# A change to a kernel

A Trainium2 kernel in raw Bass. Each change is traced through the code before it is run; then its result is given, and at the end why.

## The inputs

From the reference program:

~~~python
D_MODEL = 1024
BATCH = 1
SEQ = 512
DEPTH = 2
N_Q_HEADS = 8
N_KV_HEADS = 2
HEAD_DIM = 64
Q_GROUP = N_Q_HEADS // N_KV_HEADS
WINDOW = 128
BLOCK = 128
ROPE_THETA = 500000.0
ROT_DIM = HEAD_DIM // 4
ATTN_WIDTH = N_Q_HEADS * HEAD_DIM
KV_WIDTH = N_KV_HEADS * HEAD_DIM
NEG_INF = -1e30
CONV_WIDTH = D_MODEL // 2
CONV_K = 3
SSM_WIDTH = D_MODEL // 2
SSM_GROUP = 16
SSM_GROUPS = SSM_WIDTH // SSM_GROUP
SSM_STATE = 64
DT_MIN = 1e-3
DT_MAX = 1e-1
N_BRANCH = 3
GATE_WIDTH = N_BRANCH * D_MODEL
FFN_HIDDEN = -(-8 * D_MODEL // (3 * 256)) * 256
NORM_EPS = 1e-6
IN_SIZES = (ATTN_WIDTH, KV_WIDTH, KV_WIDTH, CONV_WIDTH, CONV_WIDTH, CONV_WIDTH, SSM_WIDTH, GATE_WIDTH)
IN_COLS = sum(IN_SIZES)
IN_SPLITS = tuple(int(v) for v in np.cumsum(IN_SIZES)[:-1])
DEPTH_2 = 1
V_DIM = 2 * HEAD_DIM
N_HEADS = D_MODEL // V_DIM
D_QK = 2 * N_HEADS * HEAD_DIM
D_V = N_HEADS * V_DIM
D_CONV = D_MODEL
CONV_WIDTH_2 = 31
D_FF = 4 * D_MODEL
N_BRANCH_2 = 2
N_MOD = 6
Q_BLOCK = 128
def setup_inputs(seed=0):
    out = dict(first_inputs(seed))
    for name, value in second_inputs(seed + 1).items():
        if name != "x":
            out[name + "_2"] = value
    return out
def setup_inputs(seed=0):
    import zlib
    import numpy as np
    out = dict(_drawn_inputs(seed))
    spreads = {}
    factors = {'ssm_a_re': 200.0,
     'lambda_q2_2': 8.0,
     'lambda_k2_2': 8.0,
     'b_gate': 4.754,
     'attn_sinks': 3.469,
     'ssm_a_im': 40.224,
     'ssm_b_re': 55.024,
     'ssm_b_im': 55.296,
     'ssm_c_re': 56.288,
     'ssm_c_im': 55.144,
     'ssm_log_dt': 44.096}
    for name, (base, spread) in spreads.items():
        noise = np.random.default_rng([zlib.crc32(name.encode()), seed]).standard_normal(out[name].shape)
        drawn = base * np.exp(spread * noise) if base else spread * noise
        out[name] = __import__('jax').numpy.asarray(drawn.astype(out[name].dtype))
    for name, factor in factors.items():
        out[name] = (out[name] * factor).astype(out[name].dtype)
    return out
~~~

## The kernel

This version passes the check below. Parts that the changes do not touch are left out, as marked.

~~~python
import concourse.bass as bass
from concourse import mybir
from contextlib import ExitStack, contextmanager
import itertools
import math
F32 = mybir.dt.float32
F32R = mybir.dt.float32r
ALU = mybir.AluOpType
ACT = mybir.ActivationFunctionType
AX = mybir.AxisListType
P = 128
T = 512
NB = T // P
D = 1024
KD = D // P
# ... lines 16 to 29 left out
ADA_W = 512
ADA_BLOCKS = 6 * 1024 // ADA_W
# ... lines 32 to 83 left out
def build(nc, d):
    with ExitStack() as top:
# ... lines 86 to 113 left out
        ps = top.enter_context(nc.psum_tensor("ps", [P, 8, T], F32))
# ... lines 115 to 153 left out
        before = [0]
# ... lines 155 to 206 left out
        def dve_add_squares(dve, steps, sq, before=0, turn=0):
# ... lines 208 to 212 left out
        def pe_sum(pe, sq, bank, sem_in=None, value=0, n_sq=1):
# ... lines 214 to 220 left out
        def dve_mean(dve, bank, turn, c_mean, width=NB, div=D):
# ... lines 222 to 287 left out
        def keep_busy(pe, u, out, n):
            s, turn = place(u, 0)
            pe.wait_ge(lo_done[s], turn + 1)
            for _ in range(n):
                pe.matmul(out, w_hi[:, s, 0:P], w_hi[:, s, 0:T], start=True, stop=True)
# ... lines 293 to 396 left out
        x_renewed = sem("x_renewed")
        h_scaled = sem("h_scaled")
# ... lines 399 to 415 left out
        ada_used = sem("ada_used")
# ... lines 417 to 451 left out
        def mixer1(l, loaded, rounded, following):
# ... lines 453 to 455 left out
            with ExitStack() as st:
# ... lines 457 to 506 left out
                with nc.Block(no_gpsimd_drain=True) as block:
# ... lines 508 to 558 left out
                    def _(pe):
# ... lines 560 to 651 left out
                        for gi, (name, p) in enumerate(G1):
# ... lines 653 to 685 left out
                            if l == 0 and gi == 2:
                                keep_busy(pe, START1[gi], outs[0], 11)
# ... lines 688 to 1252 left out
        def ffn1_first(l, loaded, rounded, following):
# ... lines 1254 to 1268 left out
            with ExitStack() as st:
# ... lines 1270 to 1275 left out
                ada_sums = sb(st, "ada_sums", [P, ADA_BLOCKS * ADA_W])
                c_col = sb(st, "c_col", [P, 3, 8])
                b_ada = sb(st, "b_ada", [P, 4 * ADA_BLOCKS])
# ... lines 1279 to 1281 left out
                with nc.Block(no_gpsimd_drain=True) as block:
                    @block.sync
                    def _(sp):
# ... lines 1285 to 1298 left out
                        def load_ada(block, buf):
                            if not (isinstance(block, int) and block < 2):
                                sp.wait_ge(ada_used, block - 1)
# ... lines 1302 to 1307 left out
                        sp.dma_start(c_col[:, 0, :], d["par2"][:, P2["c"][0]:P2["c"][1]]).then_inc(ada_par, 16)
                        sp.dma_start(b_ada[:, :], d["par2"][:, P2["b_ada"][0]:P2["b_ada"][1]]).then_inc(ada_par, 16)
                        load_chunk(1, ups, 0, 0, 0, ada_at=2)
                        load_ada(1, 1)
                        load_chunk(2, ups + per, 0, 2, 0)
                        with sp.Fori(0, n_rounds) as i:
                            for n in range(2):
                                load_chunk(2 * i + (peeled + n), first_u + n * per, i * turns, 2 * i + (peeled + n), (peeled + n) % 2)
                        load_chunk(last - 1, last_u - per, 0, last - 1, (last - 1) % 2)
                        for n in range(ups):
                            if n == 2:
                                load_ada(last, last % 2)
                            load_up(last, last_u + n, 0, n)
                        load_ada(last + 1, (last + 1) % 2)
                        for n in range(4):
                            load_down(last - 1 + n % 2, last_u + ups + n, 0, n // 2)
                        for n in range(SLOTS):
                            load_unit(sp, total + n, following(n))
                    @block.gpsimd
                    def _(pool):
                        for n in range(rounded, first_u):
                            if n == SLOTS:
                                pool_rsqrt(pool, 0)
                            rest_unit(pool, n)
                        with pool.Fori(0, n_rounds) as i:
                            for n in range(2 * per):
                                rest_unit(pool, first_u + n, i * turns)
                        for n in range(last_u - per, total + AHEAD):
                            rest_unit(pool, n)
                    @block.tensor
                    def _(pe):
                        h = [(h_hi[:, i, :], h_lo[:, i, :]) for i in range(KD)]
                        def go_up(c, u, turn0, i):
                            b = 2 * (i // 2)
                            if i % 2 == 0 and not (isinstance(c, int) and c == 0):
                                pe.wait_ge(up_free if i else gt_free, c)
                            k = i % 2
                            def ready(kt):
                                if isinstance(c, int) and c == 0 and i < 2 and 4 * k + kt in rest:
                                    pe.wait_ge(h_lo_done, rest.index(4 * k + kt) + 1)
                                if isinstance(c, int) and c == 1 and i < 2:
                                    pe.wait_ge(h_lo_done, len(rest) + 4 * k + kt + 1)
                            def between():
                                if isinstance(c, int) and c == 0 and i == 1:
                                    pe_spread(pe, rstd, SPREAD_BANK, rstd_done, 0)
                            multiply_unit(pe, u, [ps[:, b, :], ps[:, b + 1, :]], h[4 * k:4 * k + 4], k == 0, k == 1, turn0,
                                          ready=ready, between=between)
                        def go_down(c, u, turn0, i, parity, bank=4, start=True, stop=True, tile_done=None):
                            multiply_unit(pe, u, [ps[:, bank + o, :] for o in range(4)],
                                          [(hid_hi[:, parity, k, :], hid_lo[:, parity, k, :]) for k in range(2)],
                                          start, stop, turn0, tile_done=tile_done)
                        def chunk(c, u, turn0, parity):
                            for n in range(per):
                                if n in down_at:
                                    i = down_at.index(n)
                                    if i == 0:
                                        pe.wait_ge(hid_lo_done, c)
                                    if i or not (isinstance(c, int) and c == 1):
                                        pe.wait_ge(down_free, 2 * (c - 1) + i)
                                    go_down(c - 1, u + n, turn0, i, 1 - parity)
                                else:
                                    go_up(c, u + n, turn0, up_at.index(n))
                        for n in range(ups):
                            go_up(0, n, 0, n)
                            if n == 0:
                                pe_sum(pe, sq[:, 4:, :], SUM_BANK, square_sum, 1)
                        for c in range(1, peeled):
                            chunk(c, ups + (c - 1) * per, 0, c % 2)
                        with pe.Fori(0, n_rounds) as i:
                            for n in range(2):
                                chunk(2 * i + (peeled + n), first_u + n * per, i * turns, (peeled + n) % 2)
                        chunk(last - 1, last_u - per, 0, (last - 1) % 2)
# ... lines 1380 to 1387 stand in the diff
                        ins.then_inc(ada_parts, 1)
                        pe.wait_ge(hid_lo_done, last)
                        pe.wait_ge(gt_free, last + 1)
                        pe.wait_ge(up_free, last + 1)
                        go_down(last - 1, last_u + ups, 0, 0, (last - 1) % 2, bank=0, stop=False)
                        pe.wait_ge(ada_kept, 3)
                        for at, part in enumerate(of_parts):
                            for m in range(NB):
                                c = 16 * at + NB * m
                                ins = pe.matmul(ps[:, 7, c:c + NB], part[:, m * P:(m + 1) * P], ident[:, 0:P:32],
                                                start=True, stop=True)
                        ins.then_inc(ada_full, 1)
                        pe.wait_ge(hid_lo_done, last + 1)
                        go_down(last, last_u + ups + 1, 0, 0, last % 2, bank=0, start=False)
                        pe.wait_ge(mod_read, 1)
                        go_down(last - 1, last_u + ups + 2, 0, 1, (last - 1) % 2, bank=LAST_DOWN_BANK, stop=False)
                        go_down(last, last_u + ups + 3, 0, 1, last % 2, bank=LAST_DOWN_BANK, start=False,
                                tile_done=None)
                    @block.scalar
                    def _(act):
                        act_rest(act, rest, gain, h_hi, sq, lambda kt: act.wait_ge(x_ready, rest.index(kt) + 1))
                        for n in range(rounded, SLOTS):
                            round_unit(act, n)
                        tanh = Count(act, th_done)
                        hid = Count(act, hid_hi_done)
                        act.wait_ge(ada_par, 32)
                        act.activation(c_col[:, 1, :], c_col[:, 0, :], ACT.Tanh, scale=0.5).then_inc(ada_th, 1)
                        def gate(c, u, turn0):
                            multiplied(act, u, turn0)
                            if isinstance(c, int) and c == 0:
                                act.wait_ge(scaled, 1)
                            else:
                                act.wait_ge(gt_free, c)
                            tanh.done(act.activation(th[:, :, :], ps[:, 0:2, :], ACT.Tanh, scale=0.5))
                        def hidden(c, parity):
                            act.wait_ge(up_free, c + 1)
                            hid.done(act.activation(hid_hi[:, parity, :, :], act_in[:, :, :], ACT.Copy))
                        def chunk(c, u, turn0, parity):
                            for n in range(per):
                                round_unit(act, u + n + ahead, turn0)
                                if n == up_at[1]:
                                    gate(c, u + n, turn0)
                            hidden(c, parity)
                        act_keep_row(act, row[:, :])
                        gate(0, 1, 0)
                        round_unit(act, SLOTS)
                        multiplied(act, 2)
                        act_normed(act, range(0, 4), sq, h_hi)
                        round_unit(act, SLOTS + 1)
                        multiplied(act, 3)
                        act_normed(act, range(4, KD), sq, h_hi)
                        hidden(0, 0)
                        for c in range(1, peeled):
                            chunk(c, ups + (c - 1) * per, 0, c % 2)
                        with rounds(act, n_rounds, {tanh: 2, hid: 2}) as i:
                            for n in range(2):
                                chunk(2 * i + (peeled + n), first_u + n * per, i * turns, (peeled + n) % 2)
                        chunk(last - 1, last_u - per, 0, (last - 1) % 2)
                        for n in range(ups):
                            round_unit(act, last_u + n + ahead)
                            if n == 1:
                                gate(last, last_u + n, 0)
                        act.wait_ge(ada_parts, 1)
                        for part, bank in zip(of_parts, part_banks):
                            act.activation(part, bank, ACT.Copy).then_inc(ada_kept, 1)
                        hidden(last, last % 2)
                        for n in range(last_u + ups + ahead, total + 2):
                            round_unit(act, n)
                        act_next(act, range(4), next_gain, a_hi, [b_hi_32[:, kt, :] for kt in range(4)], lambda kt: act.wait_ge(down_free, 2 * last - 1))
                        round_unit(act, total + 2)
                    @block.vector
                    def _(dve):
# ... lines 1460 to 1468 left out
                        ada_steps, au = Count(dve, ada_step), Count(dve, ada_used)
# ... lines 1470 to 2009 left out
        def ffn2(hid, act_in, sums_w, raw_d, spare):
# ... lines 2011 to 2075 left out
                    for n in (4, 5):
                        load_down(per_down * r + n)
                for n in (2, 3):
                    load_down(per_down * mixes + n)
                out = d["out"].rearrange("(k p) t -> p k t", p=P)
                for kt in range(0, KD, 2):
                    if kt % 4 == 0:
                        sp.wait_ge(x_done_odd, kt // 4 + 1)
                    else:
                        sp.wait_ge(x_done, kt // 4 + 1)
                    sp.dma_start(out[:, kt:kt + 2, :], x[:, kt:kt + 2, :]).then_inc(out_done, 16)
                sp.wait_ge(out_done, 16 * (KD // 2))
            def gpsimd(pool):
                for n in range(AHEAD, SLOTS):
                    rest_unit(pool, n)
                for r in range(mixes):
                    for j in (M1, M4, M2, M6, M5, M7, M3):
                        p = pieces * r + j
                        pool.wait_ge(piece_hi, p + 1)
                        s = w_slot(p)
                        for q in range(2):
                            at = slice(512 * q, 512 * q + 512)
                            ins = pool.tensor_tensor(by_tile(w_lo[:, s, at]), source[j][:, 4 * q:4 * q + 4, :],
                                                     by_tile(w_hi[:, s, at].bitcast(F32)), ALU.subtract)
                        ins.then_inc(lo_pool, 1)
                pool_rsqrt(pool, 0)
                for kt in range(0, KD, 4):
                    pool.wait_ge(pair_scaled, kt // 4 + 1)
                    pool.tensor_tensor(x[:, kt:kt + 2, :], x[:, kt:kt + 2, :], sums[:, kt:kt + 2, :], ALU.add)\
                        .then_inc(x_done_odd, 1)
            def tensor(pe):
                half = [slice(0, 256), slice(256, 512)]
                low, high = range(4), range(4, 8)
                def of_h(tiles, t):
                    return [(b_hi[:, i, half[t]], b_lo[:, i, half[t]]) for i in tiles]
                def of_t(tiles, t):
                    return [(t_hi[:, i, half[t]], t_lo[:, i, half[t]]) for i in tiles]
                rhs = {M1: of_h(low, 0), M2: of_h(high, 0), M3: of_h(high, 1), M4: of_t(high, 0), M5: of_t(low, 0),
                       M6: of_t(high, 1), M7: of_t(low, 1)}
                bank = {M1: 0, M2: 0, M4: 1, M6: 2, M7: 2, M5: 3, M3: 3}
                def product(r, j):
                    p = pieces * r + j
                    pe.wait_ge(lo_pool, products * r + lo_of[j])
                    s = w_slot(p)
                    for q in range(2):
                        out = ps[:, bank[j], half[q]]
                        for i, (hi, lo) in enumerate(rhs[j]):
                            at = 512 * q + i * P
                            wh, wl = w_hi[:, s, at:at + P], w_lo[:, s, at:at + P]
                            pe.matmul(out, wh, hi, start=i == 0, stop=False)
                            pe.matmul(out, wh, lo, start=False, stop=False)
                            ins = pe.matmul(out, wl, hi, start=False, stop=i == 3)
                    ins.then_inc(piece_used, 1)
                def down(p, s, q, start, stop, first_bank=4, tile_done=None):
                    pe.wait_ge(lo_dve, down_number(p) + 1)
                    slot = w_slot(p)
                    def of(part, m):
                        b = hid[:, part, s % 2, :, q, :]
                        return b[:, 0:4:3, :] if m == 0 else b[:, 1:3, :]
                    for o in range(4):
                        out = ps[:, first_bank + o, :].rearrange("p (h t) -> p h t", h=2)
                        for m in range(2):
                            at = m * 512 + o * P
                            wh, wl = w_hi[:, slot, at:at + P], w_lo[:, slot, at:at + P]
                            pe.matmul(out, wh, of(0, m), start=start and m == 0, stop=False)
                            pe.matmul(out, wh, of(1, m), start=False, stop=False)
                            ins = pe.matmul(out, wl, of(0, m), start=False, stop=stop and m == 1)
                        if tile_done is not None and o < 3:
                            ins.then_inc(tile_done, 1)
                    ins.then_inc(piece_used, 1)
                h = [(b_hi[:, i, :], b_lo[:, i, :]) for i in range(KD)]
                for u in range(SLOTS):
# ... lines 2148 to 2153 stand in the diff
                for r in range(mixes):
                    if r == 0:
                        pe.wait_ge(th_done, 1)
                    else:
                        pe.wait_ge(mixed, 7 * (r - 1) + C11)
                    product(r, M1)
                    if r == 0:
                        pe.wait_ge(th_done, 2)
                        pe.wait_ge(t_rest, 1)
                    else:
                        pe.wait_ge(mixed, 7 * (r - 1) + C21)
                    product(r, M4)
                    pe.wait_ge(m1_kept, r + 1)
                    product(r, M2)
                    pe.wait_ge(hid_lo_done, halves_by(r))
                    if r == 0:
                        pe.wait_ge(th_done, 4)
                    else:
                        pe.wait_ge(down_free, 2 * r)
                    down(pieces * r + D0A, r, 0, True, False)
                    down(pieces * r + D0B, r, 1, False, True)
                    product(r, M6)
                    if r:
                        pe.wait_ge(mixed, 7 * (r - 1) + C12)
                    else:
                        pe.wait_ge(t_rest, 2)
                    product(r, M5)
                    pe.wait_ge(mixed, 7 * r + U2)
                    product(r, M7)
                    pe.wait_ge(down_free, 2 * r + 1)
                    down(pieces * r + D1A, r, 0, True, False)
                    pe.wait_ge(mixed, 7 * r + U5)
                    product(r, M3)
                    down(pieces * r + D1B, r, 1, False, r + 1 < mixes)
                pe.wait_ge(hid_lo_done, halves_by(mixes))
                down(tail, mixes, 0, False, False)
                down(tail + 1, mixes, 1, False, True)
                pe.wait_ge(mixed, 7 * mixes)
                down(tail + 2, mixes, 0, True, False, first_bank=0)
                down(tail + 3, mixes, 1, False, True, first_bank=0, tile_done=down_tile)
                pe.wait_ge(square_sum, 1)
                pe.wait_ge(squares, KD)
                pe_sum(pe, sq[:, 3:5, :], SUM_BANK, n_sq=2)
                pe_spread(pe, rstd, SPREAD_BANK, rstd_done, 0)
            def scalar(act):
                pieces_rounded = [0]
                def round_to(n):
                    while pieces_rounded[0] < min(n, total):
                        p = pieces_rounded[0]
                        r, j = divmod(p, pieces)
                        s = w_slot(p)
                        if p < SLOTS:
                            multiplied(act, p)
                        else:
                            act.wait_ge(piece_used, p - SLOTS + 1)
                        if p >= tail or j in (D0A, D0B, D1A, D1B):
                            n_down = down_number(p)
                            act.wait_ge(d_in[n_down % 2], 16 * (n_down // 2 + 1))
                            act.activation(w_hi[:, s, :], raw_d[:, n_down % 2, :], ACT.Copy).then_inc(piece_hi, 1)
                        else:
                            if j in (M1, M7):
                                act.wait_ge(pair_in[0], 32 * (r + 1))
                            if j in (M4, M2):
                                act.wait_ge(pair_in[1], 32 * (r + 1))
                            needs = {M5: 1, M6: 2, M7: 3, M3: 4}
                            if j in needs:
                                act.wait_ge(s_made, 4 * r + needs[j])
                            act.activation(by_tile(w_hi[:, s, :]), source[j], ACT.Copy).then_inc(piece_hi, 1)
                        pieces_rounded[0] += 1
                def hid_round(s, banks_of):
                    act.activation(hid[:, 0, s % 2, banks_of, :, :], act_in[:, banks_of, :, :], ACT.Copy)\
                        .then_inc(hid_hi_done, 1)
# ... lines 2226 to 2322 left out
                    mx.done(tt(act_in[:, 0, :, :], m1, by_half(0), ALU.add))
                    add_down(pieces * r + D0B, 0, first=r == 0)
                    dve.wait_ge(piece_used, pieces * r + M6 + 1)
                    mx.done(tt(u2, m1, by_half(2), ALU.add))
                    rest_down(pieces * r + D1A)
                    dve.wait_ge(piece_used, pieces * r + M5 + 1)
                    mx.done(tt(u5, u2, by_half(3), ALU.add))
                    dve.wait_ge(piece_used, pieces * r + M7 + 1)
                    mx.done(tt(u3, u2, by_half(2), ALU.add))
                    mx.done(tt(act_in[:, 2, :, :], u5, by_half(2), ALU.add))
                    mx.done(tt(act_in[:, 1, :, :], u3, by_half(1), ALU.add))
                    squares_of(act_in[:, 0:3, :, :])
                    rest_down(pieces * r + D1B)
                    hid_rest(r + 1, slice(0, 3), 2 * r + 2)
                    dve.wait_ge(piece_used, pieces * r + M3 + 1)
                    mx.done(tt(act_in[:, 3, :, :], u5, by_half(3), ALU.add))
                    squares_of(act_in[:, 3, :, :])
                hid_rest(mixes, slice(3, 4), halves_by(mixes))
                for n in range(per_down):
                    rest_down(tail + n)
                add_down(tail + 1, 1)
                def add_square(n):
                    dve.wait_ge(squares, n + 1)
                    (Count(dve, square_sum) if n == KD - 2 else step).done(
                        tt(sq[:, 4, :], sq[:, 4, :], sq[:, late[n], :], ALU.add))
                for n in range(1, 4):
                    add_square(n)
                added = Count(dve, tile_added)
                for kt in range(4):
                    if kt < 3:
                        dve.wait_ge(down_tile, kt + 1)
                    else:
                        dve.wait_ge(piece_used, total)
                    added.done(tt(sums[:, kt, :], sums[:, kt, :], ps[:, kt, :], ALU.add))
                    if kt:
                        add_square(kt + 3)
                dve_mean(dve, SUM_BANK, 0, cm)
                dve.wait_ge(spread, 1)
                dve.wait_ge(out_scaled, KD)
                ready, xd = Count(dve, pair_scaled), Count(dve, x_done)
                row = ps[:, SPREAD_BANK, :].unsqueeze(1).to_broadcast([P, 2, T])
                for kt in range(0, KD, 4):
                    ready.done(tt(sums[:, kt:kt + 2, :], sums[:, kt:kt + 2, :], row, ALU.mult))
                    there = ps[:, 2 * (kt // 4):2 * (kt // 4) + 2, :]
                    step.done(tt(there, sums[:, kt + 2:kt + 4, :], row, ALU.mult))
                    xd.done(tt(x[:, kt + 2:kt + 4, :], x[:, kt + 2:kt + 4, :], there, ALU.add))
            return sync, gpsimd, tensor, scalar, vector
        def order2():
            groups = []
            for p in range(4):
                groups += [("ua", p), ("ub", p)]
            for name in ("q", "k", "v", "gc", "ga", "cv", "wo"):
                groups += [(name, p) for p in range(4)]
            return groups
        G2 = order2()
        UNITS2 = 2 * len(G2)
        at2 = {g: i for i, g in enumerate(G2)}
        COL2 = {"ua": 0, "ub": D, "q": 2 * D, "k": 3 * D, "v": 4 * D, "gc": 5 * D, "ga": 6 * D}
        CONV_AT = 2
        SIDE_TAPS = 6
        FIRST_SIDE = TAPS - SIDE_TAPS
        TAP_BANK = 5
        FIRST_BANK = 4
        LN_AT = 18
        ITEMS2 = [(h, n) for h in range(HEADS2) for n in range(NB)]
        SUM_UNIT = 1.0 / T
        HALVES = 4
        N_STEPS = len(ITEMS2) + 3
        def halves_from(gi, half, values):
            return {divmod(HALVES * gi + half + n, HALVES): v for n, v in enumerate(values)}
        STEPS_AT = {at: [i] for at, i in halves_from(LN_AT + 3, 1, range(N_STEPS)).items()}
        HEADS_AT = halves_from(at2[("cv", 0)], 2, [(0, ), (1, ), (2, 3), (), (4, ), (5, 6), (7, )])
# ... lines 2395 to 2401 stand in the diff
        HEAD_BANK = [4, 6, 4, 6, 5, 7, 4, 6]
        KEEP_AT = {(LN_AT, 1): (0, SUM_BANK), (LN_AT + 1, 3): (1, SUM_BANK), (CV3 - 2, 3): (2, 4), (CV3 - 1, 3): (3, 5)}
        def mixer2(st, loaded, rounded, following):
            h_hi, h_lo = a_hi, a_lo
            q, k, gc = b_hi_32, b_lo_32, c_pair_32
            pr = sb(st, "m_pr", [P, 2, 2, T])
            pt = sb(st, "m_pt", [P, 2, T])
            par = sb(st, "m_par", [P, NP2_COLS])
            small = sb(st, "m_small", [P, 88])
            with ExitStack() as first:
                u = sb(first, "m_u", [P, KD, PAD + T])
                conv = sb(first, "m_conv", [P, KD, T])
                vtok = sb(first, "m_vtok", [P, NB, D])
            hid = sb(st, "f2_hid", [P, 2, 2, 4, 2, 256], F32R)
            act_in = sb(st, "f2_act_in", [P, 4, 2, 256])
            sums_w = sb(st, "f2_sums_w", [P, 2, UNIT])
            raw_d = sb(st, "f2_raw_d", [P, 2, UNIT])
            ga = sq = ln_tanh = u[:, :, 0:T]
            att = x
            cos_t, sin_t = pr[:, 0, 0, :], pr[:, 0, 1, :]
            rot, taps_w = pr[:, 1, 0, 0:P], pr[:, 1, 1, 0:TAPS * KD]
            tmp, lambdas = pt[:, 0, :], pt[:, 1, 0:4 * HD]
            glu_a, glu_b = q[:, 0:2, :], q[:, 2:4, :]
            gain1, gain_post, neg_lam, head_gain, lam_t = (small[:, 0:8], small[:, 8:16], small[:, 16:17],
                                                           small[:, 17:18], small[:, 18:22])
            stat = [small[:, 24 + 16 * b:40 + 16 * b] for b in range(2)]
            in_range = small[:, 56:88]
            picks, x_squares = small[:, 56:59], lam_t
            strip_picks = small[:, 60:62]
            weights = vtok[:, 0, 0:32 * KD].rearrange("p (k m) -> p k m", k=KD)
            kept, first_row = pt[:, 0, :], pt[:, 1, :]
            y_weighted = k[:, 2, :]
            ON_POOL = (5, 6, 7)
            MEANS_BANK, FIRST_ROW, SECOND_ROW = 5, SPREAD_BANK, 4
            scaled_in = [ps[:, b, :] for b in (5, 7, 2, 3)]
            first_sums, limits, floors = ([u[:, 2 * i + r, T:T + 16] for r in range(2)] for i in range(3))
            def sum_at(i):
                hd, n = ITEMS2[i]
                at = 4 * n + hd % 4
                return first_sums[hd // 4][:, at:at + 1]
            of_parts = [sq[:, 7, :], sq[:, 0, :], k[:, 0, :], k[:, 1, :]]
            tap_sum, tap_prod = gc[:, 4, :], [gc[:, 5 + m, :] for m in range(3)]
            half_w = pr[:, 1, 1, 256:256 + SIDE_TAPS * KD]
            def pcol(name, i=0, w=1):
                return par[:, P2[name][0] + i:P2[name][0] + i + w]
            def banks(gi):
                return ps[:, 2 * (gi % 2):2 * (gi % 2) + 2, :]
            def full(eng, gi):
                multiplied(eng, 2 * gi + 1)
            def emptied(eng, gi):
                assert not at2[("v", 0)] <= gi < at2[("v", 2)]
                eng.wait_ge(acc_free[gi % 2], gi // 2 + 1 + (2 if gi >= at2[("v", 2)] else 0))
            def v_emptied(eng, p, pair):
                eng.wait_ge(acc_free[pair], at2[("v", 0)] // 2 + p)
            def sync(sp):
                sp.dma_start(par[:, :], d["par2"][:, 0:NP2_COLS]).then_inc(small_in, 16)
                for t, n in ((taps_w, "conv_w"), (lambdas, "lambdas")):
                    sp.dma_start(t, d["par2"][:, P2[n][0]:P2[n][1]]).then_inc(small_in, 16)
                for t, n in ((rot, "rot2"), (cos_t, "cos2"), (sin_t, "sin2")):
                    sp.dma_start(t, d["const"][:, CONST[n][0]:CONST[n][1]]).then_inc(small_in, 16)
                def group(gi):
                    name, p = G2[gi]
                    w = {"cv": d["conv_w_out2"], "wo": d["w_o2"]}.get(name, d["w_in2"])
                    c = COL2.get(name, 0) + 256 * p
                    for i in range(2):
                        if 2 * gi + i >= loaded:
                            load_unit(sp, 2 * gi + i, w[512 * i:512 * i + 512, c:c + 256])
                for gi in range(len(G2)):
                    group(gi)
                    if gi == 3:
                        sp.wait_ge(x_scaled, KD)
                        sp.dma_start(spill, x[:, :, :].rearrange("p k t -> p (k t)")).then_inc(spilled, 16)
# ... lines 2474 to 2477 left out
                for n in range(SLOTS):
                    load_unit(sp, UNITS2 + n, following(n))
            def gpsimd(pool):
                pool_steps, roped = Count(pool, pool_step), Count(pool, rope_done)
                summed = Count(pool, tap_summed)
                for un in range(UNITS2 + AHEAD):
# ... lines 2484 to 2507 left out
                    if un == 2 * (LN_AT + 3) + 1:
# ... lines 2509 to 2535 left out
            def tensor(pe):
                keep_busy(pe, 0, banks(0)[:, 0, :], 4)
# ... lines 2538 to 2542 left out
                keep_busy(pe, 0, banks(0)[:, 0, :], 6)
                pe_spread(pe, rstd[:, NB:2 * NB], SPREAD_BANK, rstd_done, 0)
                keep_busy(pe, 0, banks(0)[:, 0, :], 9)
# ... lines 2546 to 2651 left out
                            strip(2, one, ga[:, 0, :], True, False)
                            strip(3, one, y_weighted, True, True)
                        ins = strip(2, gain_post[:, t:t + 1].to_broadcast([P, 32]), ga[:, t, :], False, t == 7)
                    ins.then_inc(parts, 1)
                for gi, (name, p) in enumerate(G2):
                    if gi >= 2 and name != "v":
                        emptied(pe, gi - 2)
                    outs = [banks(gi)[:, 0, :], banks(gi)[:, 1, :]]
                    for half in range(HALVES):
                        if (gi, half) == (LN_AT, 0):
                            pe.wait_ge(conv_done, 16)
                            pe.wait_ge(rope_sin, 16)
                            sum_parts(conv, range(KD), SUM_BANK)
                        if (gi, half) == (LN_AT, 2):
                            pe.wait_ge(part_kept, 1)
                            pe.matmul(ps[:, SPREAD_BANK, :], pick.to_broadcast([P, P]), of_parts[0], start=True, stop=True)\
                                .then_inc(spread, 1)
                        if (gi, half) == (LN_AT + 1, 2):
                            pe.wait_ge(squares, KD)
                            sum_parts(sq, range(KD), SUM_BANK)
                        if (gi, half) == (LN_AT + 2, 0):
                            pe.wait_ge(part_kept, 2)
                            for n in range(NB):
                                ins = pe.matmul(ps[:, SUM_BANK, n:n + 1], of_parts[1][:, n * P:(n + 1) * P], pick,
                                                start=True, stop=True)
                            ins.then_inc(sums_done, 1)
                        if (gi, half) == (LN_AT + 2, 1):
                            pe_spread(pe, rstd, SUM_BANK, rstd_done, 1)
                        i, o = half // 2, half % 2
                        for s in STEPS_AT.get((gi, half), []):
                            slot(s)
                        if (gi, half) == (CV3 - 2, 2):
                            head_parts(0, 4)
                        if (gi, half) == (CV3 - 1, 0):
                            head_columns(0, 6)
                        if (gi, half) == (CV3 - 1, 2):
                            head_parts(1, 5)
                        if (gi, half) == (CV3, 0):
                            head_columns(1, 7)
                        for hd in SPREADS_AT.get((gi, half), []):
                            spread_head(hd)
                        def ready(kt):
                            if gi == 0:
                                pe.wait_ge(h_lo_done, 4 * i + kt + 1)
                            if name == "cv" and p == 0:
                                pe.wait_ge(prod_lo, 4 * i + kt + 1)
                            if name == "wo" and p == 0:
                                pe.wait_ge(prod_lo, 8 + 4 * i + kt + 1)
                        if name == "v":
                            v_half(gi, half)
                            continue
                        multiply_unit(pe, 2 * gi + i, outs, h[4 * i:4 * i + 4], i == 0, i == 1, only=o, ready=ready,
                                      tile_done=first_tile if name == "wo" and p == 3 and half == 2 else None)
                    if gi == 0:
                        pe.wait_ge(first_root, 1)
                        for n in range(NB):
                            ins = pe.matmul(ps[:, FIRST_BANK, n * P:(n + 1) * P],
                                            rstd[:, n:n + 1].to_broadcast([P, P]), ident[:, :], start=True, stop=True)
                        ins.then_inc(first_spread, 1)
                    if 9 <= gi <= 16:
                        src = (q if gi < 13 else k)[:, 2 * ((gi - 9) % 4):2 * ((gi - 9) % 4) + 2, :]
                        emptied(pe, gi - 1)
                        if gi > 9:
                            pe.wait_ge(rope_sin, 2 * (gi - 9))
                        for o in range(2):
                            ins = pe.matmul(ps[:, 6 + o, :], rot, src[:, o, :], start=True, stop=True)
                        ins.then_inc(c7_full, 1)
                wo_sums()
                emptied(pe, len(G2) - 2)
                keep_busy(pe, UNITS2, ps[:, 0, :], 2)
                pe.wait_ge(part_kept, 5)
                for n in range(NB):
                    ins = pe.matmul(ps[:, MEANS_BANK, 3 * n:3 * n + 3], kept[:, n * P:(n + 1) * P], picks, start=True, stop=True)
# ... lines 2725 to 2730 stand in the diff
                step = Count(act, act_step)
                ahead = [rounded]
                def prefetch(n):
                    while ahead[0] < min(n, UNITS2 + AHEAD):
                        round_unit(act, ahead[0])
                        ahead[0] += 1
                prefetch(SLOTS)
                for kt in range(KD):
                    act.wait_ge(normed, kt + 1)
                    act.activation(h_hi[:, kt, :], sq[:, kt, :], ACT.Identity, bias=mod[:, kt:kt + 1])\
                        .then_inc(h_hi_done, 1)
                pa = Count(act, par_act)
                act.wait_ge(par_dve, 1)
                pa.done(act.activation(lam_t[:, 2:4], lam_t[:, 0:2], ACT.Exp))
                def exps(i):
                    hd, n = ITEMS2[i]
                    w = (n + 1) * P
                    act.wait_ge(s_max, i + 1)
                    if i >= 2:
                        act.wait_ge(pt_full, i - 1)
                    for c in range(2):
                        ed.done(act.activation(pr[:, i % 2, c, 0:w], ps[:, 4 + c, 0:w], ACT.Exp,
                                               bias=stat[i % 2][:, 2 + c:3 + c],
                                               accum_out=stat[i % 2][:, 5:6] if c else sum_at(i)))
                def pt_copy(i):
                    hd, n = ITEMS2[i]
                    w = (n + 1) * P
                    act.wait_ge(pt_full, i + 1)
                    act.activation(pt[:, i % 2, 0:w], ps[:, 6, 0:w], ACT.Copy).then_inc(pt_done, 1)
                def o_copy(i):
                    hd, n = ITEMS2[i]
                    act.wait_ge(o_full, i + 1)
                    if i == 0:
                        act.wait_ge(spilled, 16)
                    act.activation(att[:, hd, n * P:(n + 1) * P], ps[:, 7, 0:P], ACT.Copy, scale=SUM_UNIT)\
                        .then_inc(o_hi, 1)
                ed, lt = Count(act, exps_done), Count(act, ln_th)
                n_prod = [0]
                def take_v(p, pair):
                    act.activation(vtok[:, 2 * pair:2 * pair + 2, 256 * p:256 * p + 256], ps[:, 2 * pair:2 * pair + 2, 0:256],
                                   ACT.Copy).then_inc(acc_free[pair], 1)
                def prod_round(dst, src, scale):
                    n_prod[0] += 1
                    act.wait_ge(prod_ready, n_prod[0])
                    act.activation(dst, src, ACT.Copy, scale=scale).then_inc(prod_hi, 1)
                for gi, (name, p) in enumerate(G2):
                    two = slice(2 * p, 2 * p + 2)
                    done = acc_free[gi % 2]
                    def slot(i):
                        if 2 <= i < len(ITEMS2) + 2:
                            pt_copy(i - 2)
                        if 3 <= i:
                            o_copy(i - 3)
                        for kt in PRODUCTS_AT.get((gi, half), []):
                            multiplied(act, 2 * at2[("ga", 3)] + kt // 4)
                            prod_round(h_hi[:, kt, :], conv[:, kt, :], 0.5)
                        if i < len(ITEMS2):
                            exps(i)
                    tap_half = gi - CONV_AT
                    if 0 <= tap_half < 2 * KD:
                        kt = tap_half // 2
                        act.wait_ge(glu_done, kt // 2 + 1)
                        act.wait_ge(half_w_done, 1)
                        if tap_half:
                            act.wait_ge(tap_summed, 5 * (tap_half // 2) + 2 * (tap_half % 2))
                        for m in range(3):
                            j = 3 * (tap_half % 2) + m
                            w = half_w[:, KD * j + kt:KD * j + kt + 1]
                            src = u[:, kt, FIRST_SIDE + j:FIRST_SIDE + j + T]
                            bias = pcol("conv_b", kt) if j == 0 else 0.0
                            act.activation(tap_prod[m], src, ACT.Identity, scale=w, bias=bias).then_inc(tap_made, 1)
                    if gi == LN_AT + 1:
# ... lines 2803 to 2878 left out
                round_unit(act, UNITS2 + AHEAD)
# ... lines 2880 to 2892 left out
            def vector(dve):
# ... lines 2894 to 3020 left out
                for gi, (name, p) in enumerate(G2):
# ... lines 3022 to 3025 left out
                    if gi == LN_AT:
# ... lines 3027 to 3029 left out
                    if gi == LN_AT + 2:
# ... lines 3031 to 3038 left out
                    for half in range(HALVES):
# ... lines 3040 to 3048 left out
                        for kt in GATED_AT.get((gi, half), []):
# ... lines 3050 to 3183 left out
        with ExitStack() as st:
            mixer, room = mixer2(st, SLOTS, AHEAD, first_of_ffn2)
            ffn = ffn2(*room)
            units_m, units_f = before[0], before[0] + UNITS2
# ... lines 3188 to 3305 left out
~~~

## The check

Each version is built for the chip and then run in the instruction-level simulator with its race detector on. The run must end, and the outputs must be finite and agree with the reference within bounds. A version can fail by a data race, a semaphore race, a deadlock, NaN or inf, wrong values, a read of memory that it has not written, or a refusal by the build. The simulator fills memory that was never written with NaN and refuses most reads of bytes that still belong to an earlier tile.

## Change 1, to the kernel above

~~~diff
--- before.py
+++ after.py
@@ -1380,8 +1380,10 @@
                         for n in range(ups):
                             go_up(last, last_u + n, 0, n)
                         pe.wait_ge(down_free, 2 * (last - 1))
-                        pe.wait_ge(ada_used, ADA_BLOCKS)
+                        pe.wait_ge(ada_used, ADA_BLOCKS - 1)
                         for b in range(ADA_BLOCKS):
+                            if b == ADA_BLOCKS - 1:
+                                pe.wait_ge(ada_used, ADA_BLOCKS)
                             g = slice(32 * (b % 4), 32 * (b % 4) + 32)
                             ins = pe.matmul(ps[g, 4 + b // 4, :], ones[:, 0:1].to_broadcast([P, 32]),
                                             ada_sums[:, b * T:(b + 1) * T], start=True, stop=True)
@@ -2148,6 +2150,8 @@
                     q, k = divmod(u, 2)
                     def ready(kt):
                         if q == 0:
+                            if (k, kt) in ((0, 1), (0, 2)):
+                                keep_busy(pe, 2, ps[:, 4, :], 3)
                             pe.wait_ge(h_made, 4 * k + kt + 1)
                     multiply_unit(pe, u, [ps[:, 4 * q, :], ps[:, 4 * q + 1, :]], h[4 * k:4 * k + 4], k == 0, k == 1,
                                   ready=ready)
@@ -2395,7 +2399,7 @@
         CV_TAKEN_AT = {(at2[("cv", p + 1)], 1): at2[("cv", p)] for p in range(2)}
         CENTRED_AT = halves_from(LN_AT + 2, 1, [range(n, n + 2) for n in range(0, KD, 2)])
         TANH_AT = halves_from(LN_AT + 2, 2, [range(n, n + 2) for n in range(0, KD, 2)])
-        GATED_AT = halves_from(LN_AT + 2, 3, [range(n, n + 2) for n in range(0, KD, 2)])
+        GATED_AT = halves_from(LN_AT + 3, 1, [range(n, n + 2) for n in range(0, KD, 2)])
         PRODUCTS_AT = halves_from(at2[("ga", 3)], 2, [range(n, n + 2) for n in range(0, KD, 2)])
         CV3 = at2[("cv", 3)]
         SPREADS_AT = {(CV3 - 1, 3): range(0, 2), (CV3, 0): range(2, 4), (CV3, 3): range(4, 8)}
@@ -2725,6 +2729,7 @@
                 ins.then_inc(sums_done, 1)
                 keep_busy(pe, UNITS2, ps[:, 0, :], 5)
                 pe_spread(pe, rstd[:, 0:NB], FIRST_ROW, rstd_done, 4)
+                keep_busy(pe, UNITS2, ps[:, 0, :], 3)
                 pe_spread(pe, rstd[:, NB:2 * NB], SECOND_ROW, rstd_done, 5)
                 keep_busy(pe, UNITS2, ps[:, 0, :], 10)
             def scalar(act):
~~~

### Trace

1. The hunks in order:
   - Hunk 1: the `ada_used` wait before the ada matmuls becomes 11. A wait for 12 is added before b = 11. It touches `ada_sums` and banks 4 to 6.
   - Hunk 2: in ffn2, `ready` for q = 0, k = 0, kt = 1 and 2 gains `keep_busy(pe, 2, ps[:, 4, :], 3)`. It touches bank 4, slot of unit 2 and `lo_done`.
   - Hunk 3: `GATED_AT` starts at (LN_AT + 3, 1) instead of (LN_AT + 2, 3). It touches `conv` and `ln_tanh`.
   - Hunk 4: three idle matmuls into bank 0 go between the two row spreads.

2. Hunk 1. ADA_BLOCKS = 6144 // 512 = 12. Do blocks 0 to 10 have their sums at `ada_used` 11? `load_ada` waits `ada_used, block - 1` before it reuses one of two buffers, so block b's use is count b + 1. Count 11 covers b = 0..10, and b = 11 is read only after `pe.wait_ge(ada_used, ADA_BLOCKS)`. The DVE lines themselves are left out; one queue makes these counts in FIFO order. For b = 0..3 the output is bank 4, for 4..7 bank 5, for 8..11 bank 6, one 32-partition quadrant each. `pe.wait_ge(down_free, 2 * (last - 1))` still stands in front. The last count was already required before, so no new cycle arises.

3. Hunk 3, positions. LN_AT = 18. `GATED_AT` becomes (21,1), (21,2), (21,3), (22,0) for tiles 0-1 up to 6-7. `TANH_AT` is (20,2), (20,3), (21,0), (21,1), so each tanh pair is issued earlier than its gating. `ga` shares `u[:, :, 0:T]` with `ln_tanh`; the ga groups are 24 to 27, after (22,0). Products start at (27,2). The first ACT `exps(0)` at (21,1) waits for `s_max` from DVE at that same half. The first gating pair needs tanh from (20,2), already issued. The last pair, at (22,0), needs tanh from (21,1), after DVE has passed its own (21,1). No cycle shows. The gating body is left out, so its other operands remain unseen.

4. Hunk 4. Bank 0 is the target of the preceding `keep_busy(pe, UNITS2, ps[:, 0, :], 5)`, after `emptied(pe, len(G2) - 2)`, and of the ten that follow. The new call sits between them with the same unit and bank. Rows go to SPREAD_BANK and bank 4. The access adds nothing unordered with another engine.

5. Hunk 2, weights. `keep_busy` waits `lo_done[s]` for unit 2, then reads `w_hi` for that slot. Pool rests units AHEAD to SLOTS - 1 at the head of its ffn2 stream, and the slot cannot be refilled before PE uses unit 2. Both matmul operands stay present. The printed lines show no dependence of that rounding on unit 0.

6. Hunk 2, output. Unit 0 accumulates in banks 0 and 1, since `ps[:, 4 * q, :]` with q = 0 is bank 0. Bank 4 therefore does not damage the open sum, and units 2 and 3 restart it with k == 0. But who still reads bank 4? Just before ffn2, mixer2 sets `MEANS_BANK, FIRST_ROW, SECOND_ROW = 5, SPREAD_BANK, 4` and issues `pe_spread(pe, rstd[:, NB:2 * NB], SECOND_ROW, rstd_done, 5)`. Bank 4 holds the second norm's row, spread immediately before the h tiles are awaited.

7. The ordering of that row's readers. For kt = 0, PE waits `h_made` >= 1. At kt = 1 the new matmuls are issued before `h_made` >= 2, and at kt = 2 before `h_made` >= 3. Thus only tiles 0 and then 1 are known to be made. Formerly bank 4 was first written by unit 2, after unit 1 had waited `h_made` up to 4 + 3 + 1 = 8. The consumer lines are left out. The names indicate their shape: `scaled_in` is four PSUM banks 5, 7, 2, 3 for eight tiles, apart from bank 4. If those banks are cycled, tile 4 cannot be scaled until tile 0's bank is read, and later scalings still take the row from bank 4.

8. What the overlap does. The new matmuls write all 128 partitions and 512 columns of bank 4 with start=True. Neither `lo_done` for unit 2 nor `h_made` >= 1 orders all the readers for later tiles. The Trainium skill's PSUM page makes a TensorE write against a DVE or ACT read in one bank and quadrant a collision, and requires a semaphore guard. A later reader would also take a product instead of the norm's row. An SBUF copy of the row, or all scaling done before the first h tile, would close this; the printed lines show neither.

9. Weighing. Hunks 1 and 4 close on their waits and bank order; hunk 3 closes as far as printed. The riskiest access is the write to `ps[:, 4, :]` after one finished h tile, on the bank where SECOND_ROW was just spread. The row readers are unseen, so the fault is probable, not proved. The forecast is a data race on bank 4, which the race detector would report ahead of wrong values.

Verdict before the run: it fails with a data race (chance of passing: 38 in 100).

### Result

The version failed with a data race.

~~~text
PsumBankConflict: PSUM bank conflict (core 0): DVE READ(ps) and the earlier PE WRITE(ps) both use PSUM bank 4, partitions 0-31, and nothing orders them: the earlier instruction is PE instruction #10600 and engine DVE is only synchronized with PE instructions through #10584.
Prior Instruction I-18253 :  PE Matmult out=[dt.float32@ps_set+2048:[[4096, 128], [1, 512]]] in=[dt.float32r@sb_w_hi_set+2048:[[4096, 128], [1, 512]], dt.float32r@sb_w_hi_set+2048:[[4096, 128], [1, 128]]] start_tensor_calc=True stop_tensor_calc=True tile_size=(128, 128) tile_position=(0, 0) 
Current Instruction I-23038 : DVE TensorScalarPtr wait:S[x_renewed]>=3 out=[dt.float32@ps_set+1024:[[4096, 128], [1, 512]]] in=[dt.float32@sb_x_set+1024:[[4096, 128], [1, 512]], dt.float32@sb_mod_set+34:[[48, 128], [1, 1]], dt.float32@ps_set+2048:[[4096, 128], [1, 512]]] op0=AluOpType.mult reverse0=False op1=AluOpType.mult reverse1=False apply_transpose=False is_tensor_scalar_addr=False is_scalar_tensor_tensor=True is_tensor_tensor_scan=False negate_second_output=False  update:S[h_scaled]++1
~~~

## Trying a fix

Steps 6 to 9 found it: offset 2048 is bank 4, I-18253 is hunk 2's idle matmul, I-23038 scales tile 2 into bank 2. The idle writes need a bank without readers: bank 1, emptied by `emptied(pe, len(G2) - 2)`, used before unit 0's second output opens there.

~~~diff
--- before.py
+++ after.py
@@ -2149,8 +2149,10 @@
                 for u in range(SLOTS):
                     q, k = divmod(u, 2)
+                    idle_at = [1, 2] if u == 0 else []
                     def ready(kt):
                         if q == 0:
-                            if (k, kt) in ((0, 1), (0, 2)):
-                                keep_busy(pe, 2, ps[:, 4, :], 3)
+                            if kt in idle_at:
+                                idle_at.remove(kt)
+                                keep_busy(pe, 2, ps[:, 1, :], 3)
                             pe.wait_ge(h_made, 4 * k + kt + 1)
                     multiply_unit(pe, u, [ps[:, 4 * q, :], ps[:, 4 * q + 1, :]], h[4 * k:4 * k + 4], k == 0, k == 1,
~~~

Bank 4 keeps the row until unit 2. The main risk is an already open sum in bank 1. From #10584 to #10600, ten idle matmuls, three products and three new matmuls likely fit, so output 0 runs alone first. The list keeps a repeated `ready` from overwriting output 1. Left-out readers of bank 1, or wrong values hidden from hunk 3, remain possible but less likely. Chance of passing: 83 in 100.

The patched version passed the check.

The run confirms that bank 1 frees the second row of this conflict and gives right values in the simulator; the patched version was not run on a chip. All six idle matmuls stay, no wait is added and nothing of the change is given up. That unit 0's second output opens after them was a guess at the left-out `multiply_unit`. No other printed place shows the slip.

## Why change 1 failed

The Trainium skill's PSUM page makes a TensorE write and a VectorE read of one bank and quadrant a collision unless something keeps them apart. Before the change, unit 1's wait for `h_made` >= 8 stood in front of the next write to the row's bank. On a chip, accesses overlapping in time would raise the `PSUM_COLLISION` error and could corrupt the read, and late readers could take a product instead of the row (not run).

The trace in hindsight. The forecast was right. Steps 6 and 7 decided it: bank 4 holds the second row, and `h_made` >= 1 leaves later scalings unordered.

Step 6 is false in "spread immediately before the h tiles are awaited": `keep_busy(pe, UNITS2, ps[:, 0, :], 10)` stands between, ten matmuls. It is also wrong in "units 2 and 3 restart it with k == 0": only unit 2 has k == 0 and restarts bank 4, while unit 3 has k == 1 and adds to it.

Steps 7 and 8 inferred the readers of bank 4 from names, their lines being left out; the message shows such a reader. Step 3 rested on an unseen gating body. The patched version keeps hunks 1, 3 and 4 and passes with them together, so those doubts are settled for the simulator only, and no hunk was tested alone.

To carry over. When matmuls are added or moved, idle ones included, check that every access by another engine to the PSUM bank and quadrants that they write is ordered before or after them, whether or not the bytes overlap; a wait for one tile need not cover reads made for later tiles.
